# A change to a kernel

A Trainium2 kernel in Tile for eight cores. Each change is traced through the code before it is run; then its result is given, and at the end why.

## The inputs

From the reference program:

~~~python
D_MODEL = 1024
BATCH = 1
SEQ = 512
DEPTH = 2
CTX_LEN = 256
GRID_W = 64
N_MIXERS = 3
E_BRANCH = 2 * D_MODEL
MLA_HEADS = D_MODEL // 64
MLA_NOPE = 128
MLA_ROPE = 64
MLA_V = 128
MLA_WIDTH = MLA_HEADS * MLA_V
MLA_Q_RANK = D_MODEL // 4
MLA_KV_RANK = D_MODEL // 8
MLA_SPLITS = (MLA_Q_RANK, MLA_Q_RANK + MLA_KV_RANK, MLA_Q_RANK + MLA_KV_RANK + MLA_ROPE)
MLA_IN = MLA_Q_RANK + MLA_KV_RANK + MLA_ROPE + MLA_WIDTH
ROPE_BASE = 10000.0
Q_BLOCK = 128
S5_GROUP = 16
S5_GROUPS = E_BRANCH // S5_GROUP
S5_STATE = 64
S5_CHUNK = 128
DT_MIN = 0.001
DT_MAX = 0.1
CONV_WIDTH = 31
CONV_PAD = CONV_WIDTH // 2
DEEPNORM_ALPHA = (2.0 * DEPTH) ** 0.25
DEEPNORM_BETA = (8.0 * DEPTH) ** -0.25
NORM_EPS = 1e-6
kernel_name = "hybrid_mla_s5_conformer_dit_block"
~~~

## The kernel

This version passes the check below. Parts that the changes do not touch are left out, as marked.

~~~python
import math
import numpy as np
import concourse.bass as bass
from concourse import mybir
from concourse.masks import make_identity
BF = mybir.dt.bfloat16
F32 = mybir.dt.float32
ALU = mybir.AluOpType
AF = mybir.ActivationFunctionType
AX = mybir.AxisListType
ALL8 = ("core_a", "core_b", "hbm")
RG = [list(range(8))]
SCALE = 192.0 ** -0.5
ALPHA = 4.0 ** 0.25
EPS = 1e-6
TWO_PI = 2.0 * math.pi * (1.0 - 1e-6)
MAGIC = 1.5 * 2.0 ** 23
WARMA, WARM0, WARMB, WARMC, WARM1, WARM2, WARM3, WARM4 = 0, 8, 4, 1, 3, 5, 2, 1
PUMP_A, PUMP_O, PUMP_Q = ((0, 1, 1), (1, 1, 1), (1, 1, 1), (1, 1, 1), (0, 0, 0), (0, 0, 0)), 1, 2
def input_shard_spec():
    return {
        "x": (None, ALL8, None),
        "ctx": (None, ALL8, None),
        "w_mod": (None, None, ALL8),
        "b_mod": (None, ALL8),
        "mla_w_uq": (None, None, ALL8),
        "mla_w_uk": (None, None, ALL8, None),
        "mla_w_uv": (None, None, ALL8, None),
        "s5_lam_re": (None, None, ALL8, None),
        "s5_lam_im": (None, None, ALL8, None),
        "s5_log_dt": (None, None, ALL8),
        "s5_b_re": (None, None, ALL8, None, None),
        "s5_b_im": (None, None, ALL8, None, None),
        "s5_c_re": (None, None, ALL8, None, None),
        "s5_c_im": (None, None, ALL8, None, None),
        "s5_d": (None, ALL8),
    }
def _rope_tables():
    t = np.arange(512)
    r, c = (t // 64).astype(np.float32), (t % 64).astype(np.float32)
    inv = (np.float32(10000.0) ** (-np.arange(16, dtype=np.float32) / np.float32(16))).astype(np.float32)
    ar, ac = r[:, None] * inv, c[:, None] * inv
    ang = np.concatenate([ar, ar, ac, ac], -1).astype(np.float32)
    return np.cos(ang).astype(np.float32), np.sin(ang).astype(np.float32)
def _constants():
# ... lines 46 to 53 left out
    for h in range(2):
        for cs_, tab in enumerate((cos, sin)):
            qt[64 * h:64 * h + 32, cs_, 0:8] = tab[::64, 0:32].T * SCALE
            qt[64 * h + 32:64 * h + 64, cs_, :] = tab[0:64, 32:64].T * SCALE
# ... lines 58 to 67 left out
LIFE = dict(
    crow=0, bmrow=0, gnb=0, krtab=0, wdn=0, wm0=0, csil=0, crem=0, mmine0=0, xT=0, hf32=0, hh=0, hl=0, ssq=0, sqj=0, rst=0, qk=0,
    rt=0, snd=0, ctab=1, wrot=2, wrope=2, wuq=1, wuk=1, wT=1, wabs=2, qtab=2, wga=1, HA=1, qa=3, qf=3, qp=3, r1=2, r2=2, G=3, ckn=3, oT=3, vT=4, wuv=3,
    pe=3, pt=3, nm=3, sm=3, rs=3, gT=3, VG=4, wm1=3, cs=3, mmine1=3, wout0=4, xp=8, gtb0=4, gr0=4, sel=5, st=4, mv=4, rs0=4, h2s=5,
    lngb=5, gr1=7, us=6, U=7, Vb=6, W=6, Z=6, rta=6, rtb=6, xa0=6, xa1=6, xa2=6, xa3=6,
    X=7, Win=6, CA=7, Tt=7, Ct=6, St=6, dec=6, yg=7, ysn=8, YG0=8, YG1=8, wu=6, wg=8, wgl=8, H2=8, xrow=0, bgrow=8,
    lamr=0, ldt=0, LT=3, y17=3, f17=3, t17=3, m17=3, yk=3, tk=3, s17=3, c17=3, brawr=5, brawi=5, crwr=5, crwi=5, bt=5, drow=5,
)
LIFE.update(rta=6, W=6, Z=6, xa=6, xb=6, Vb0=6, Vb1=6, rta0=6, rta1=6, W0=6, W1=6, Z0=6, Z1=6, xa0=6, xa1=6, xb0=6, xb1=6, Vb00=6, Vb01=6, Vb10=6, Vb11=6, rtb0=6, rtb1=6, rtb2=6, rtb3=6, yg0=7, yg1=7, dI=5, mg0=1, mg1=6, hm=5, xn=5, gr0=2, uT=6, usel=6, xres=8, sel1=8, pw0=5, pw1=5, pw=5, nidb=5, lnrow=1)
LIFE.update(mods1=5, lnT=5, xlat=4, xctx=4, xpl=8, xpc=4, xnl=5, xnc=5, h2l=5, h2c=5, hml=5, hmc=5, msl=8, msc=5, stl=4, stc=4, mvl=4, mvc=4)
LIFE.update({n: 3.5 for n in ("oT", "pe", "pt", "ckn", "wuv", "nm", "sm", "rs", "gT")})
LIFE.update({n: 2 for n in ("y17", "f17", "t17", "yk", "tk", "s17", "c17", "m17")})
for _n in ("Pp", "BB", "CC", "Bbd", "px", "pa", "pb", "dcol", "Kc", "kt0", "kt1"):
    LIFE[_n] = 5
def _life(name):
    return LIFE.get(name, 3 if name.startswith("p_") else 5 if name.startswith("px") else 99)
def _top(name):
    return _life(name) >= 4 and name not in ("wout0", "wout1", "wgl", "H2", "YG0", "YG1", "OG") or name.startswith("p_")
class Arena:
    def __init__(self, pool, size):
        self.pool, self.size, self.placed, self.stage, self.rings = pool, size, [], 0, {}
    def sb(self, shape, dt, name, life=None, top=None):
        if life is None:
            life = _life(name)
        n = 1
        for d in shape[1:]:
            n *= d
        n = -(-n * (4 if dt == F32 else 2) // 32) * 32
        busy = [(o, m) for o, m, b in sorted(self.placed) if b >= self.stage]
        if _top(name) if top is None else top:
            off = self.size - n
            for o, m in sorted(busy, key=lambda e: -(e[0] + e[1])):
                if off < o + m and off + n > o:
                    off = o - n
        else:
            off = 0
            for o, m in busy:
                if off + n > o and off < o + m:
                    off = o + m
        if not (0 <= off and off + n <= self.size):
            ends = [0]
            holes = []
            for o, m in busy + [(self.size, 0)]:
                if o > ends[0]:
                    holes.append((ends[0], o - ends[0]))
                ends[0] = max(ends[0], o + m)
            assert False, (name, n, self.stage, holes)
        self.placed.append((off, n, life))
        return self.pool.tile(shape, dt, name=name, offset=off)
    def tile(self, shape, dt, name, tag=None, bufs=2):
        tag = tag or name
        r = self.rings.setdefault(tag, [0, []])
        if len(r[1]) < bufs:
            r[1].append(self.sb(shape, dt, name=tag if bufs == 1 else f"{tag}{len(r[1])}", life=_life(tag), top=_top(tag)))
        t = r[1][r[0] % bufs]
        r[0] += 1
        return t
def kernel(tc, ins, outs):
    E = mybir.EngineType
    with tc.sbuf_pool(name="const", bufs=1) as cp, tc.psum_pool(name="ps", bufs=2) as ps, \
            tc.tile_pool(name="dram", bufs=1, space=bass.MemoryType.DRAM) as dr, \
            tc.manual_schedule(engines={E.PE, E.DVE, E.Activation, E.Pool, E.SP}):
        _body(tc, ins, outs, cp, ps, dr)
def _body(tc, ins, outs, cp, ps, dr):
    nc = tc.nc
    out = outs[0]
    V, S, P, T = nc.vector, nc.scalar, nc.gpsimd, nc.tensor
# ... lines 135 to 140 left out
    sb = wk.sb
    def psS():
        return ps.tile([128, 1024], F32, name="psS", tag="S", bufs=3)
    def psM(dt=F32):
        return ps.tile([128, 512 if dt == F32 else 1024], dt, name="psM" + ("f" if dt == F32 else "b"), tag="M")
    def after(dma, inst):
        tc.add_manual_dep(dma.ins, inst.ins.name, mybir.DependencyInfo(mybir.DependencyClass.Sync, mybir.DependencyReason.DATA), reason="load order")
        return dma
    def exchange(*pieces, stream=None):
        dsts = [b[0] for p in pieces for b in p]
        with tc.collective(replica_groups=RG, shared_outs=dsts, sems=len(pieces), stream=stream) as cc:
            incs = []
            for sem, piece in zip(cc.sems, pieces):
                inc = 0
                for dst, src, pat, kind in piece:
                    inc += cc.remote_dma_broadcast_einops(dst, src, remote_sem=sem, **{kind: pat})
                incs.append(inc)
            for sem, piece, inc in zip(cc.sems, pieces, incs):
                cc.wait_inc(sem, inc, acquire=[b[0] for b in piece])
    LD = nc.sync.dma_start
    LA = nc.scalar.dma_start
# ... lines 162 to 177 left out
    LA(out=bmrow[:], in_=ins["b_mod"][:, :].rearrange("l (t p) -> (l t) p", p=128))
    LD(out=xrow[0:64, :], in_=ins["x"][0])
    LD(out=xrow[64:96, :], in_=ins["ctx"][0])
    LD(out=cst[:], in_=ct_d[:, :])
    LD(out=ctab[:].rearrange("p a b -> p (a b)"), in_=qt_d[:, :])
    LD(out=wdn[:, 0:4], in_=kpn(ins["mla_w_in"][0, 0:512, 0:448]))
    idb = sb([128, 128], BF, "idb")
    nhalf = sb([128, 1], F32, "nhalf")
    P.memset(nhalf[:], -0.5)
    make_identity(nc, idb[:])
    zero = sb([128, 512], BF, "zero")
    P.memset(zero[:], 0.0)
    idf = sb([128, 128], F32, "idf")
    V.tensor_copy(out=idf[:], in_=idb[:])
    act_t = sb([128, 1], F32, "act_t")
    def act_table(func):
        S.activation(out=act_t[:], in_=nhalf[:], func=func)
    def warm(n, ring=None):
        w = (ring or psM)()
        for _ in range(n):
            T.matmul(w[:, 0:512], zero[:, 0:128], zero[:], start=True, stop=True)
    def rsqrt_eps(o, i, p):
        P.tensor_scalar(out=o, in0=i, scalar1=EPS, scalar2=None, op0=ALU.add)
        P.tensor_tensor(out=o, in0=o, in1=nhalf[0:p, :].to_broadcast([p, o.shape[1]]), op=ALU.pow)
    act_table(AF.Silu)
    csil = sb([16, 128], F32, "csil")
    S.activation(out=csil[:], in_=crow[:], func=AF.Silu)
# ... lines 205 to 208 left out
    V.tensor_copy(out=cs[:, 0, :], in_=pm[:, 0:16])
    V.tensor_tensor(out=crem[:, 0, :], in0=pm[:, 0:16], in1=cs[:, 0, :], op=ALU.subtract)
    V.tensor_copy(out=cs[:, 1, :], in_=crem[:, 0, :])
    V.tensor_tensor(out=cs[:, 2, :], in0=crem[:, 0, :], in1=cs[:, 1, :], op=ALU.subtract)
# ... lines 213 to 215 left out
    V.tensor_copy(out=bmT[:], in_=pmb[:, 0:6])
    box = {}
    prep = s5_prep(nc, tc, locals())
    def run(units, n=1000):
        for _ in range(min(n, len(units))):
            units.pop(0)()
    prep["raw"]()
    warm(WARMA)
    mods, mgs = {}, {}
    def mod_send(l):
        pm = psM()
        for t in range(3):
            for k in range(8):
                T.matmul(pm[:, 6 * t:6 * t + 6], wm[l][:, k, 128 * t:128 * t + 128], cs[:, :, k::8], start=(k == 0), stop=(k == 7))
        mine = sb([128, 3, 2], F32, f"mmine{l}")
        V.tensor_reduce(out=mine[:], in_=pm[:, 0:18].rearrange("p (t s c) -> p t c s", t=3, s=3), axis=AX.X, op=ALU.add)
        i = V.tensor_tensor(out=mine[:], in0=mine[:], in1=bmT[:, 3 * l:3 * l + 3].unsqueeze(2).to_broadcast([128, 3, 2]), op=ALU.add)
        m = sb([128, 24, 2], F32, f"mods{l}")
        exchange([(m[:].rearrange("p (r t) c -> p r (t c)", r=8), mine[:].rearrange("p t c -> p (t c)"), "R p f -> S p R f", "repeat")], stream="m")
        mods[l] = m
        return i
    def mod_recv(l):
        sc1 = sb([128, 8, 2], F32, f"sc1_{l}")
        V.tensor_scalar(out=sc1[:], in0=mods[l][:, 8:16, :], scalar1=1.0, scalar2=None, op0=ALU.add)
        mgs[l] = sb([128, 8, 2], BF, f"mg{l}")
        P.tensor_copy(out=mgs[l][:], in_=mods[l][:, 16:24, :])
        return mods[l], sc1
    sent = mod_send(0)
    after(LD(out=wdn[:, 4:8], in_=kpn(ins["mla_w_in"][0, 512:1024, 0:448])), box.get("gate", sent))
# ... lines 245 to 262 left out
    V.tensor_copy(out=xT[:].rearrange("p k t -> p (k t)"), in_=pxb[:, 0:768])
# ... lines 264 to 275 left out
        S.activation(out=hh[:, sl, :], in_=hf32[:, sl, :], func=AF.Copy)
    for q in range(2):
        sl = slice(4 * q, 4 * q + 4)
        V.tensor_tensor(out=hl[:, sl, :], in0=hf32[:, sl, :], in1=hh[:, sl, :], op=ALU.subtract)
    HA = sb([128, 8, 768], BF, "HA")
# ... lines 281 to 293 left out
    V.tensor_copy(out=wrope[:].rearrange("p k (h n) -> p k h n", h=2), in_=wuq[:].rearrange("p k (h n) -> p k h n", h=2)[:, :, :, 128:192])
# ... lines 295 to 307 left out
        S.activation(out=sqj[:, 0:b - a], in_=pD[0:96, a:b], func=AF.Square, scale=(b - a) ** -0.5, accum_out=ssq[:, c:c + 1])
    for h in range(2):
        V.tensor_copy(out=wT[:, h].rearrange("p a c -> p (a c)"), in_=wtp[h][:, 0:384])
# ... lines 311 to 321 left out
    def gate_rows(l):
        mg = mgs[l]
        pg = psM(BF)
        for k in range(8):
            T.transpose(pg[0:2, 128 * k:128 * k + 128], mg[:, k, :], idb[:])
        gr = sb([2, 1024], BF, f"gr{l}")
        S.activation(out=gr[:], in_=pg[0:2, :], func=AF.Copy)
        return gr
    sel = sb([2, 96], BF, "sel")
    P.tensor_copy(out=sel[:, 0:64], in_=idb[0:2, 0:1].to_broadcast([2, 64]))
    P.tensor_copy(out=sel[:, 64:96], in_=idb[0:2, 1:2].to_broadcast([2, 32]))
# ... lines 333 to 338 left out
    V.tensor_tensor(out=rt[:, 0, :], in0=pD[0:96, 384:448], in1=krtab[:, 0:64], op=ALU.mult)
    V.tensor_tensor(out=rt1[:, :, 0, :], in0=krp[:, :, 1, :], in1=ksn[:, :, 0, :], op=ALU.mult)
    V.tensor_tensor(out=rt1[:, :, 1, :], in0=krp[:, :, 0, :], in1=ksn[:, :, 1, :], op=ALU.mult)
    V.scalar_tensor_tensor(out=qk[:, 0:256], in0=pD[0:96, 0:256], scalar=rst[:, 0:1], in1=gnb[:, 0:256], op0=ALU.mult, op1=ALU.mult)
    V.tensor_tensor(out=qk[:, 384:512].rearrange("p (a b) -> p a b", a=2),
                    in0=rt[:, 0:1, :].to_broadcast([96, 2, 64]), in1=rt[:, 1:2, :].to_broadcast([96, 2, 64]), op=ALU.add)
    V.scalar_tensor_tensor(out=qk[:, 256:384], in0=pD[0:96, 256:384], scalar=rst[:, 1:2], in1=gnb[:, 256:384], op0=ALU.mult, op1=ALU.mult)
    pT = psM()
    snd = sb([128, 4, 2, 96], BF, "snd")
    G = sb([128, 4, 2, 768], BF, "G")
# ... lines 349 to 353 left out
        S.activation(out=snd[:, b0:b0 + 2, 0, :], in_=src, func=AF.Copy)
# ... lines 355 to 364 left out
        S.activation(out=wabs[:, h, :, 0, :], in_=pwv, func=AF.Copy, scale=SCALE)
        V.scalar_tensor_tensor(out=wabs[:, h, :, 1, :], in0=pwv, scalar=SCALE, in1=wabs[:, h, :, 0, :], op0=ALU.mult, op1=ALU.subtract)
# ... lines 367 to 372 left out
    for ri, nm in (("r", "re"), ("i", "im")):
# ... lines 374 to 384 left out
    box.update(Braw=Braw, Crow=Crow, drow=drow)
    xpl = sb([128, 512], F32, "xpl")
# ... lines 387 to 395 left out
    wout0 = sb([128, 16, 1024], BF, "wout0")
# ... lines 397 to 399 left out
    def qtab_fill():
        for g in range(4):
            r = slice(32 * g, 32 * g + 32)
            src = (ctab[r, :, 0:8].unsqueeze(3) if g % 2 == 0 else ctab[r].unsqueeze(2)).to_broadcast([32, 2, 8, 64])
            P.tensor_copy(out=qtab[r], in_=src)
# ... lines 405 to 412 left out
        S.activation(out=gT[:, h, :], in_=pg[:, 0:768], func=AF.Silu)
# ... lines 414 to 423 left out
    S.activation(out=gtb0[:], in_=pg[:, 0:768], func=AF.Copy)
# ... lines 425 to 428 left out
    V.tensor_copy(out=lnT[:], in_=pb[:, 0:16])
# ... lines 430 to 434 left out
    def qproj(h):
        pq.append(psS())
        for i, (wh, gh) in enumerate([(0, 0), (0, 1), (1, 0)]):
            for kt in range(2):
                for lo, hi in ((0, 512), (512, 768)):
                    T.matmul(pq[h][:, lo:hi], wabs[:, h, kt, wh, :], G[:, kt, gh, lo:hi], start=(i == 0 and kt == 0), stop=(i == 2 and kt == 1))
    def qsplit(h):
        S.activation(out=qa[:, h, 0, :], in_=pq[h][:, 0:768], func=AF.Copy)
        V.tensor_tensor(out=qa[:, h, 1, :], in0=pq[h][:, 0:768], in1=qa[:, h, 0, :], op=ALU.subtract)
# ... lines 444 to 463 left out
    V.tensor_tensor(out=r2[:], in0=pr2[:], in1=qtab[:, 1].rearrange("p a b -> p (a b)"), op=ALU.mult)
    V.tensor_tensor(out=r1[:], in0=pr[:, 0:512], in1=qtab[:, 0].rearrange("p a b -> p (a b)"), op=ALU.mult)
    V.tensor_tensor(out=r1[:], in0=r1[:], in1=r2[:], op=ALU.add)
    S.activation(out=qf[:, 0, :], in_=pr[:, 0:768], func=AF.Copy, scale=SCALE)
    S.activation(out=qp[:, 0, :], in_=r1[:], func=AF.Copy)
    V.scalar_tensor_tensor(out=qf[:, 1, :], in0=pr[:, 0:768], scalar=SCALE, in1=qf[:, 0, :], op0=ALU.mult, op1=ALU.subtract)
    V.tensor_tensor(out=qp[:, 1, :], in0=r1[:], in1=qp[:, 0, :], op=ALU.subtract)
    qsplit(1)
    S.activation(out=ckn[:].rearrange("p k c -> p (k c)"), in_=pb[:, 0:768], func=AF.Copy)
# ... lines 473 to 477 left out
    VG = sb([128, 2, 8, 96], BF, "VG")
    pvs = {}
    def vproj(sl, w):
        pvs[w] = pv = psS()
        for h in range(2):
            T.matmul(pv[:, 512 * h:512 * h + w], wuv[:, h, :], oT[:, h, sl], start=True, stop=True)
    def vgate(sl, w, hs):
        V.tensor_tensor(out=vT[:, hs, sl], in0=pvs[w][:].rearrange("p (h t) -> p h t", h=2)[:, hs, 0:w], in1=gT[:, hs, sl], op=ALU.mult)
    def vsend(sl, dst):
        exchange([(VG[:, :, :, dst], vT[:, :, sl].rearrange("p h (s t) -> p h s t", s=8), "R p h S t -> S p h R t", "rearrange")], stream="v")
    LAT, CTX = slice(0, 512), slice(512, 768)
    parts = []
    for nm, m, x_, gt_, pair, tok, dst in (("l", 2, xlat, gtb0[:, 0:512], cst[:, 129:257], slice(0, 64), slice(256, 768)),
                                           ("c", 4, xctx, gtb0[:, 512:768], cst[:, 289:417], slice(64, 96), slice(0, 256))):
        n, w = 1024 // m, 128 // m
        parts.append(dict(nm=nm, m=m, n=n, w=w, x=x_, gt=gt_, pair=pair, tok=tok, dst=dst, c=len(parts), J=n // 128))
    lat, con = parts
    def project(q, k0, k1):
        n, w = q["n"], q["w"]
        if k0 == 0:
            q["po"] = psS()
        po = q["po"]
        for k in range(k0, k1):
            h, r = k // 8, k % 8
            for i in range(q["m"]):
                T.matmul(po[w * i:w * i + w, 0:n], VG[:, h, r, q["tok"]], wout0[:, 2 * r + h, n * i:n * i + n],
                         start=(k == 0), stop=(k == 15), skip_group_check=True, tile_position=(0, w * i))
    tiles = [dict(qs=slice(128 * qi, 128 * qi + 128), blk=((slice(128 * qi, 128 * qi + 128), 0, 0, 512), (slice(128 * qi, 128 * qi + 128), 512, 512, 256)), w=768, j=1)
             for qi in range(4)]
    tiles.append(dict(qs=CTX, blk=((slice(512, 640), 0, 512, 256), (slice(640, 768), 512, 512, 256)), w=256, j=2))
    def qk_nope(t, h):
        for qs, c, k0, n in t["blk"]:
            po, ks = t["S"][h][:, c:c + n], slice(k0, k0 + n)
            T.matmul(po, qa[:, h, 0, qs], G[:, 2, 0, ks], start=True, stop=False)
            T.matmul(po, qa[:, h, 0, qs], G[:, 2, 1, ks], start=False, stop=False)
            T.matmul(po, qa[:, h, 1, qs], G[:, 2, 0, ks], start=False, stop=False)
    def qk_rope(t):
        for qs, c, k0, n in t["blk"]:
            qr = qp if k0 == 0 else qf
            for i, (a, b) in enumerate(((0, 0), (0, 1), (1, 0))):
                for h in range(2):
                    hp = slice(64 * h, 64 * h + 64)
                    T.matmul(t["S"][h][:, c:c + n], qr[hp, a, qs], G[hp, 3, b, k0:k0 + n], start=False, stop=(i == 2))
    def tbuf(t):
        t["pe"] = wk.tile([128, 2, 768], BF, name="pe", tag="pe", bufs=3)
        t["nm"] = wk.tile([128, 2, 2], F32, name="nm", tag="nm", bufs=3)
        t["sm"] = wk.tile([128, 2, 2], F32, name="sm", tag="sm", bufs=3)
        t["rs"] = wk.tile([128, 2, 2], F32, name="rs", tag="rs", bufs=3)
    def tmax(t, hs=(0, 1)):
        w, j = t["w"], t["j"]
        for h in hs:
            src = t["S"][h][:, 0:768].unsqueeze(1) if j == 1 else t["S"][h][:].rearrange("p (j k) -> p j k", j=2)[:, :, 0:w]
            V.tensor_reduce(out=t["nm"][:, h, 0:j], in_=src, axis=AX.X, op=ALU.max, negate=True)
    def texp(t, h):
        w = t["w"]
        for j in range(t["j"]):
            S.activation(out=t["pe"][:, h, w * j:w * j + w], in_=t["S"][h][:, 512 * j:512 * j + w], func=AF.Exp, bias=t["nm"][:, h, j:j + 1], scale=1.0,
                         accum_out=t["sm"][:, h, j:j + 1])
    def tnorm(t, h):
        w, j = t["w"], t["j"]
        V.reciprocal(out=t["rs"][:, h, 0:j], in_=t["sm"][:, h, 0:j])
        for i in range(j):
            p = t["pe"][:, h, w * i:w * i + w]
            V.tensor_scalar(out=p, in0=p, scalar1=t["rs"][:, h, i:i + 1], scalar2=None, op0=ALU.mult)
    def trans(t, mid=None):
        w, nj = t["w"], t["j"]
        n = w * nj
        t["pt"] = pt = wk.tile([128, 2, 768], BF, name="pt", tag="pt", bufs=2)
        for h in range(2):
            pb = psM(BF)
            for kt in range(w // 128):
                for j in range(nj):
                    o = 128 * (nj * kt + j)
                    T.transpose(pb[:, o:o + 128], t["pe"][:, h, w * j + 128 * kt:w * j + 128 * kt + 128], idb[:])
            if h == 0:
                V.tensor_copy(out=pt[:, h, 0:n], in_=pb[:, 0:n])
                if mid:
                    mid()
            else:
                S.activation(out=pt[:, h, 0:n], in_=pb[:, 0:n], func=AF.Copy)
    def pv_(t):
        po = psM()
        nk, nq = t["w"] // 128, 128 * t["j"]
        for kt in range(nk):
            T.matmul(po[:, 0:2 * nq], ckn[:, 6 - nk + kt, :], t["pt"][:, :, nq * kt:nq * kt + nq], start=(kt == 0), stop=(kt == nk - 1))
        S.activation(out=oT[:, :, t["qs"]], in_=po[:, 0:2 * nq].rearrange("p (h q) -> p h q", h=2), func=AF.Copy)
    for i in range(5):
        cur = tiles[i]
        prv = tiles[i - 1] if i else None
        cur["S"] = [psS()]
        qk_nope(cur, 0)
        if i == 0:
            run(prep["work"], PUMP_O)
        cur["S"].append(psS())
        qk_nope(cur, 1)
        run(prep["work"], PUMP_A[i][0])
        if prv:
            tnorm(prv, 0)
            tnorm(prv, 1)
        qk_rope(cur)
        run(prep["work"], PUMP_A[i][1])
        if i >= 2 and i < 4:
            pv_(tiles[i - 2])
# ... lines 581 to 588 left out
            trans(prv)
        if i == 0:
            mod_send(1)
        run(prep["work"], PUMP_A[i][2])
        if i < 2:
            prep["px"][2 * i + 4]()
            prep["px"][2 * i + 5]()
        if i == 2:
            prep["pool_pw"].pop(0)(P)
    HEAD, TAIL = slice(0, 384), slice(384, 512)
    tmax(cur, (0,))
    trans(prv, mid=lambda: tmax(cur, (1,)))
    pv_(tiles[2])
    texp(cur, 0)
    pv_(tiles[3])
    texp(cur, 1)
    vproj(HEAD, 384)
    for h in range(2):
        vgate(HEAD, 384, slice(h, h + 1))
    tnorm(cur, 0)
    vproj(TAIL, 128)
    vgate(TAIL, 128, slice(0, 2))
    vsend(LAT, slice(0, 64))
    tnorm(cur, 1)
    wk.stage = 3.5
    prep["taps_mm"](0)
    prep["pool_pw"].pop(0)(P)
    warm(WARM1, psS)
    trans(cur)
    prep["taps_mm"](1)
    warm(WARM3, psS)
    pv_(cur)
    prep["skip_gain"]()
    vproj(CTX, 256)
    vgate(CTX, 256, slice(0, 2))
    vsend(CTX, slice(64, 96))
    for j0 in range(2):
        prep["taps_out"](j0)
    warm(WARM4, psS)
    project(lat, 0, 16)
    prep["scan_cos"]()
    m1, sc1 = mod_recv(1)
    Am = sb([128, 8, 2], F32, "Am")
    Bm = sb([128, 8, 2], F32, "Bm")
    V.tensor_tensor(out=Am[:], in0=sc1[:], in1=lnT[:, 0:8].unsqueeze(2).to_broadcast([128, 8, 2]), op=ALU.mult)
    V.tensor_tensor(out=Bm[:], in0=sc1[:], in1=lnT[:, 8:16].unsqueeze(2).to_broadcast([128, 8, 2]), op=ALU.mult)
    V.tensor_tensor(out=Bm[:], in0=Bm[:], in1=m1[:, 0:8, :], op=ALU.add)
    wk.stage = 4
    wu = sb([128, 8, 256], BF, "wu")
    LD(out=wu[:], in_=kpn(ins["s5_w_in"][0, :, bass.ds(pid * 256, 256)]))
    prep["tt_load"]()
    prep["pool_pw"].pop(0)(P)
    run(prep["work"], 4)
    H2 = sb([128, 8, 768], BF, "H2")
    def gated(q):
        q["xp"] = xpl if q is lat else sb([128, q["n"]], F32, "xp" + q["nm"])
        V.tensor_tensor(out=q["xp"][:], in0=q["po"][:, 0:q["n"]], in1=q["gt"], op=ALU.mult)
    def moments(q):
        xp, mv = q["xp"], sb([128, 2], F32, "mv" + q["nm"])
        q["mv"] = mv
        V.scalar_tensor_tensor(out=xp[:], in0=q["x"][:], scalar=ALPHA, in1=xp[:], op0=ALU.mult, op1=ALU.add)
        q["st"] = st = sb([128, 6], F32, "st" + q["nm"])
        V.bn_stats(out=st[:], in_=xp[:])
    def spread(q):
        mv = q["mv"]
        V.bn_aggr(out=mv[:], in_=q["st"][:])
        V.scalar_tensor_tensor(out=mv[:, 1:2], in0=mv[:, 0:1], scalar=mv[:, 0:1], in1=mv[:, 1:2], op0=ALU.mult, op1=ALU.add)
    def pair_up(q):
        q["pst"] = psM()
        T.matmul(q["pst"][:, 0:2], q["pair"], q["mv"][:], start=True, stop=True)
    def rstd(q):
        q["ms"] = ms = sb([128, 4], F32, "ms" + q["nm"])
        V.tensor_copy(out=ms[:, 0:2], in_=q["pst"][:, 0:2])
        V.scalar_tensor_tensor(out=ms[:, 2:3], in0=ms[:, 0:1], scalar=ms[:, 0:1], in1=ms[:, 1:2], op0=ALU.mult, op1=ALU.subtract)
        V.tensor_scalar(out=ms[:, 2:3], in0=ms[:, 2:3], scalar1=-1.0, scalar2=EPS, op0=ALU.mult, op1=ALU.add)
        P.tensor_tensor(out=ms[:, 3:4], in0=ms[:, 2:3], in1=nhalf[:], op=ALU.pow)
    def normed(q):
        q["xn"] = sb([128, q["n"]], BF, "xn" + q["nm"])
        V.tensor_scalar(out=q["xn"][:], in0=q["xp"][:], scalar1=q["ms"][:, 0:1], scalar2=q["ms"][:, 3:4], op0=ALU.subtract, op1=ALU.mult)
        q["h2"] = sb([128, q["J"], q["m"], q["w"]], BF, "h2" + q["nm"])
    hpieces = []
    def modulate(q, j0):
        n, w, J, m, c = q["n"], q["w"], q["J"], q["m"], q["c"]
        kv = lambda t: t[:].rearrange("p (i j) c -> p j i c", i=m)[:, j0:j0 + 2, :, c:c + 1].to_broadcast([128, 2, m, w])
        ph = psM(BF)
        for j in range(2):
            T.transpose(ph[:, 128 * j:128 * j + 128], q["xn"][:, 128 * (j0 + j):128 * (j0 + j) + 128], idb[:])
        phv = ph[:, 0:256].rearrange("p (j i t) -> p j i t", j=2, i=m)
        if j0 == 0:
            hm = sb([128, 2, m, w], F32, "hm" + q["nm"])
            V.tensor_tensor(out=hm[:], in0=phv, in1=kv(Am), op=ALU.mult)
            V.tensor_tensor(out=q["h2"][:, 0:2], in0=hm[:], in1=kv(Bm), op=ALU.add)
        else:
            for j in range(2):
                for i in range(m):
                    k = J * i + j0 + j
                    S.activation(out=q["h2"][:, j0 + j, i, :], in_=phv[:, j, i, :], func=AF.Identity, scale=Am[:, k, c:c + 1], bias=Bm[:, k, c:c + 1])
        dst = H2[:, m * j0:m * j0 + 2 * m, q["dst"]]
        hpieces.append([(dst.rearrange("p k (r t) -> p k r t", r=8), q["h2"][:, j0:j0 + 2].rearrange("p j i t -> p (j i) t"), "R p k t -> S p k R t", "repeat")])
    project(con, 0, 16)
    gated(lat)
    moments(lat)
    spread(lat)
    pair_up(lat)
    run(prep["win_p"], 1)
    gated(con)
    rstd(lat)
    moments(con)
    normed(lat)
    spread(con)
    pair_up(con)
    rstd(con)
    modulate(lat, 0)
    modulate(lat, 2)
    normed(con)
    modulate(con, 0)
    exchange(*hpieces, stream="g")
    msl = lat["ms"]
    run(prep["work"])
    run(prep["win_p"], PUMP_Q)
    warm(WARM2, psS)
    wk.stage = 5
    wg = sb([128, 8, 256], BF, "wg")
    wgl = sb([128, 16, 512], BF, "wgl")
    bgrow = sb([4, 128], BF, "bgrow")
    lnh = sb([128, 4, 512], BF, "lnh")
    for l in range(2):
        for i, nm in enumerate(("ln_g", "ln_b")):
            for h in range(2):
                LD(out=lnh[64 * h:64 * h + 64, 2 * l + i, :], in_=ins[nm][l:l + 1, 512 * h:512 * h + 512].to_broadcast([64, 512]))
    LD(out=bgrow[0:2, :], in_=ins["s5_b_glu"][0, bass.ds(pid * 256, 256)].rearrange("(k p) -> k p", p=128))
    LD(out=bgrow[2:4, :], in_=ins["s5_b_glu"][0, bass.ds(pid * 256 + 2048, 256)].rearrange("(k p) -> k p", p=128))
    LD(out=wg[:], in_=kpn(ins["s5_w_in"][0, :, bass.ds(pid * 256 + 2048, 256)]))
    for q in range(4):
        rows = slice(512 * q, 512 * q + 512)
        LD(out=wgl[:, 4 * q:4 * q + 4, 0:256], in_=kpn(ins["s5_w_glu"][0, rows, bass.ds(pid * 256, 256)]))
        LD(out=wgl[:, 4 * q:4 * q + 4, 256:512], in_=kpn(ins["s5_w_glu"][0, rows, bass.ds(pid * 256 + 2048, 256)]))
# ... lines 726 to 729 left out
        P.tensor_copy(out=usel[:, w, :].rearrange("p (s x) -> p s x", x=144)[:, :, 0:16], in_=cst[:, 257 + 16 * w:273 + 16 * w].unsqueeze(1).to_broadcast([128, 8, 16]))
    sel1 = sb([2, 128], BF, "sel1")
    P.tensor_copy(out=sel1[:], in_=idb[0:2, 0:1].to_broadcast([2, 128]))
    wk.stage = 6
    s5_main(nc, tc, locals(), box)
def s5_prep(nc, tc, L):
    V, S, P, T = nc.vector, nc.scalar, nc.gpsimd, nc.tensor
    sb, wk, psM, psS = L["sb"], L["wk"], L["psM"], L["psS"]
    idb, cst, lamr, ldt, box = (L[k] for k in ("idb", "cst", "lamr", "ldt", "box"))
    LD, dr = L["LD"], L["dr"]
    act_table = L["act_table"]
    g = {}
    def w1(shape, dt, name):
        return wk.tile(shape, dt, name=name, tag=name, bufs=1)
    def n16(nm):
        g[nm] = w1([128, 16], F32, "p_" + nm)
        return g[nm]
    tt_ = lambda o, a, b, op: P.tensor_tensor(out=o, in0=a, in1=b, op=op)
    def reduce_turns(o, y, t):
        V.tensor_scalar(out=t, in0=y, scalar1=MAGIC, scalar2=MAGIC, op0=ALU.add, op1=ALU.subtract)
        V.tensor_tensor(out=o, in0=y, in1=t, op=ALU.subtract)
    def raw():
        P.tensor_copy(out=lamr[64:96, :], in_=ldt[64:96, :].to_broadcast([32, 64]))
        act_table(AF.Exp)
        pb = psM(BF)
        for h in range(2):
# ... lines 756 to 761 left out
        V.tensor_scalar(out=lr[:], in0=LT[:, 0, :], scalar1=-1e-4, scalar2=None, op0=ALU.min)
        S.activation(out=dt[:], in_=LT[:, 2, :], func=AF.Exp)
# ... lines 764 to 766 left out
        V.scalar_tensor_tensor(out=tt[:], in0=LT[:, 1, :], scalar=1.0 / (2.0 * math.pi), in1=dt[:], op0=ALU.mult, op1=ALU.mult)
        reduce_turns(f[:], tt[:], tmp[:])
        ea, th, sn, sh2, cs = (n16(s) for s in ("ea", "th", "sn", "sh2", "cs"))
        y17, f17, t17, m17, s17, c17 = (w1([128, 16, 17], F32, s) for s in ("y17", "f17", "t17", "m17", "s17", "c17"))
        g.update(y17=y17, f17=f17, t17=t17, m17=m17, s17=s17, c17=c17)
        j17 = cst[:, 96:113].unsqueeze(1).to_broadcast([128, 16, 17])
        S.activation(out=th[:], in_=da[:], func=AF.Tanh, scale=0.5)
        S.activation(out=ea[:], in_=da[:], func=AF.Exp)
        P.tensor_tensor(out=m17[:], in0=da[:].unsqueeze(2).to_broadcast([128, 16, 17]), in1=j17, op=ALU.mult)
        P.tensor_tensor(out=y17[:], in0=f[:].unsqueeze(2).to_broadcast([128, 16, 17]), in1=j17, op=ALU.mult)
        S.activation(out=m17[:], in_=m17[:], func=AF.Exp)
        act_table(AF.Silu)
        S.activation(out=sn[:], in_=f[:], func=AF.Sin, scale=TWO_PI)
        S.activation(out=sh2[:], in_=f[:], func=AF.Sin, scale=TWO_PI / 2)
# ... lines 781 to 821 left out
    def factor():
# ... lines 823 to 839 left out
        for ri, (a1, a2, op) in enumerate((("r", "i", ALU.subtract), ("i", "r", ALU.add))):
# ... lines 841 to 843 left out
            for h in range(2):
                P.tensor_copy(out=Bbd[64 * h:64 * h + 64, ri, :, h, :], in_=BB[64 * h:64 * h + 64, ri])
    def scan_cos():
        tk = g["tk"]
        P.tensor_tensor(out=tk[:], in0=tk[:], in1=tk[:], op=ALU.mult)
        P.tensor_scalar(out=box["Ct"][:].rearrange("p d (g k) -> p (d g) k", k=48), in0=tk[:], scalar1=-2.0, scalar2=1.0, op0=ALU.mult, op1=ALU.add)
# ... lines 850 to 864 left out
    def powers_wide(d, hg, a):
        def f():
            t = w1([128, 4, 17, 16], BF, f"px{d}{hg}{a}")
            g0 = 8 * d + 4 * hg
            S.activation(out=t[:], in_=g["Pp"][:, a, g0:g0 + 4, :].unsqueeze(3).to_broadcast([128, 4, 17, 16]), func=AF.Copy)
            Px.setdefault((d, hg), []).append(t)
        return f
    px = [powers_wide(d, hg, a) for d, hg in blocks for a in range(2)]
    def ca_first(d, hg, ri, c):
        def f():
            if "CA" not in box:
                box["CA"] = sb([128, 2, 2, 8, 17, 16], BF, "CA")
            CC = g["CC"]
            cb = CC[:, c, 128 * d + 64 * hg:128 * d + 64 * hg + 64].rearrange("p (g o) -> p g o", g=4).unsqueeze(2).to_broadcast([128, 4, 17, 16])
            g["ta"] = wk.tile([128, 4, 17, 16], BF, name="pa", tag="pa", bufs=3)
            V.tensor_tensor(out=g["ta"][:], in0=Px[d, hg][0][:], in1=cb, op=ALU.mult)
        return f
    def ca_second(d, hg, ri, c):
        def f():
            CC, ta = g["CC"], g["ta"]
            cb = CC[:, c, 128 * d + 64 * hg:128 * d + 64 * hg + 64].rearrange("p (g o) -> p g o", g=4).unsqueeze(2).to_broadcast([128, 4, 17, 16])
            tb = wk.tile([128, 4, 17, 16], BF, name="pb", tag="pb", bufs=3)
            V.tensor_tensor(out=tb[:], in0=Px[d, hg][1][:], in1=cb, op=ALU.mult)
            for h2 in range(2):
                g2 = slice(2 * h2, 2 * h2 + 2)
                P.tensor_tensor(out=box["CA"][:, d, ri, 4 * hg + 2 * h2:4 * hg + 2 * h2 + 2], in0=ta[:, g2], in1=tb[:, g2], op=ALU.add)
        return f
# ... lines 892 to 895 left out
    def skip_gain():
        drow = box["drow"]
        pb = psM(BF)
        T.transpose(pb[:, 0:2], drow[:], idb[0:2, 0:2])
        dcol = w1([128, 2], F32, "dcol")
        V.tensor_copy(out=dcol[:], in_=pb[:, 0:2])
        g["dI"] = w1([128, 2, 16], F32, "dI")
        for j in range(2):
            V.tensor_scalar(out=g["dI"][:, j, :], in0=cst[:, 113:129], scalar1=dcol[:, j:j + 1], scalar2=None, op0=ALU.mult)
        g["Kc"] = w1([128, 2, 31, 16], BF, "Kc")
        g["kd"] = dr.tile([8, 2, 16, 496], BF, name="kd")
    def taps_mm(j0):
        CA, Bbd = box["CA"], g["Bbd"]
        g["pk", j0] = pk = psS()
        for d in range(2):
            for ri in range(2):
                for q in range(4):
                    gp = 2 * q + j0
                    T.matmul(pk[32 * q:32 * q + 32, 256 * d:256 * d + 256],
                             Bbd[:, ri, 8 * d + gp].rearrange("p a i -> p (a i)"),
                             CA[:, d, ri, gp, 0:16, :].rearrange("p t o -> p (t o)"),
                             start=(ri == 0), stop=(ri == 1), tile_position=(0, 32 * q))
    def taps_out(j0):
        dI, Kc, kd, pk = g["dI"], g["Kc"], g["kd"], g["pk", j0]
        k0 = pk[:, 0:256].rearrange("p (l o) -> p l o", o=16)
        k1 = pk[:, 256:512].rearrange("p (l o) -> p l o", o=16)
        S.activation(out=Kc[:, j0, 16:31, :], in_=k0[:, 1:16, :], func=AF.Copy)
        S.activation(out=Kc[:, j0, 14::-1, :], in_=k1[:, 1:16, :], func=AF.Copy)
        kt = w1([128, 2, 16], F32, f"kt{j0}")
        S.activation(out=kt[:], in_=pk[:, 0:512].rearrange("p (d l o) -> p d l o", d=2, o=16)[:, :, 0, :], func=AF.Copy)
        P.tensor_tensor(out=kt[:, 0, :], in0=kt[:, 0, :], in1=dI[:, j0, :], op=ALU.add)
        P.tensor_tensor(out=Kc[:, j0, 15, :], in0=kt[:, 0, :], in1=kt[:, 1, :], op=ALU.add)
        LD(out=kd[:, j0], in_=Kc[:, j0].rearrange("p l o -> p (l o)"))
    def tt_load():
        kd = g["kd"]
        box["Tt"] = Tt = sb([128, 2, 16, 256], BF, "Tt")
        kv = kd[:].rearrange("q j i w -> i (q j) w")
        for tau in range(16):
            s, sbk = tau % 8, tau // 8
            w0 = 16 * (15 - tau)
            LD(out=Tt[16 * s:16 * s + 16, sbk], in_=kv[:, :, w0:w0 + 256])
    win_v, win_p = [], []
    def win_unit(d, hg, ri):
        a1, a2 = (0, 1) if ri == 0 else (1, 0)
        key = (d, hg, ri)
        def prod(i, a):
            def f(E=V):
                if "Win" not in box:
                    box["Win"] = sb([128, 2, 2, 2, 8, 128], BF, "Win")
                    g["nidb"] = w1([128, 128], BF, "nidb")
                    V.tensor_scalar(out=g["nidb"][:], in0=idb[:], scalar1=-1.0, scalar2=None, op0=ALU.mult)
                BB = g["BB"]
                px = Px[d, hg][i]
                px = px[:, :, 15::-1, :] if d == 0 else px[:, :, 0:16, :]
                t = wk.tile([128, 4, 16, 16], BF, name=f"pw{i}", tag=f"pw{i}", bufs=8)
                g[key, i] = t
                E.tensor_tensor(out=t[:], in0=px, in1=BB[:, a, 8 * d + 4 * hg:8 * d + 4 * hg + 4, :].unsqueeze(2).to_broadcast([128, 4, 16, 16]), op=ALU.mult)
            return f
        def comb():
            def f(E=S):
                ta, tb = g[key, 0], g[key, 1]
                pw = psS()
                for sbk in range(2):
                    for q in range(4):
                        o = 512 * sbk + 128 * q
                        for t_, i_ in ((ta, idb), (tb, g["nidb"] if ri == 0 else idb)):
                            T.matmul(pw[:, o:o + 128], t_[:, q, 8 * sbk:8 * sbk + 8, :].rearrange("p s i -> p (s i)"), i_[:],
                                     start=(t_ is ta), stop=(t_ is tb))
                dst = box["Win"][:, d, ri, :, 4 * hg:4 * hg + 4].rearrange("p s g c -> p s (g c)")
                src = pw[:].rearrange("p (s x) -> p s x", s=2)
                if E is V:
                    V.tensor_copy(out=dst, in_=src)
                else:
                    S.activation(out=dst, in_=src, func=AF.Copy)
            return f
        win_v.extend([prod(0, a1), prod(1, a2)])
        win_p.append(comb())
    for d, hg in blocks:
        for ri in range(2):
            win_unit(d, hg, ri)
    work = ca + win_v[0:4] + win_v[6:15]
    pool_pw = win_v[4:6] + win_v[15:16]
    return dict(px=px, raw=raw, scan_angles=scan_angles, chunk_angles=chunk_angles, skip_gain=skip_gain, powers=powers, factor=factor, c_mat=c_mat, taps_mm=taps_mm, taps_out=taps_out,
                work=work, pool_pw=pool_pw, win_p=win_p, tt_load=tt_load, scan_cos=scan_cos)
def s5_main(nc, tc, L, pr):
    V, S, P, T = nc.vector, nc.scalar, nc.gpsimd, nc.tensor
    sb, wk, psM, psS = L["sb"], L["wk"], L["psM"], L["psS"]
    idb, idf, cst, H2, wu, wg, wgl, bgrow = (L[k] for k in ("idb", "idf", "cst", "H2", "wu", "wg", "wgl", "bgrow"))
    xres, msl, gate_rows, sel1, lnh, out, warm, act_table, nhalf = (L[k] for k in ("xpl", "msl", "gate_rows", "sel1", "lnh", "out", "warm", "act_table", "nhalf"))
    exchange, LD, after, ins, usel = (L[k] for k in ("exchange", "LD", "after", "ins", "usel"))
    Win, CA, Tt, Ct, St, dec = (pr[k] for k in ("Win", "CA", "Tt", "Ct", "St", "dec"))
    YG = [sb([128, 8, 512], BF, f"YG{h}") for h in range(2)]
    uT = sb([128, 2, 768], BF, "uT")
    U = sb([128, 16, 128], BF, "U")
    pus = [psM() for _ in range(2)]
    combs = L["prep"]["win_p"]
    for ks in (range(0, 4), range(4, 8)):
        for b in range(2):
            for k in ks:
                T.matmul(pus[b][:], wu[:, 4 * (k % 2) + k // 2, 128 * b:128 * b + 128], H2[:, k, 256:768], start=(k == 0), stop=(k == 7))
    pc = psS()
    for b in range(2):
        for k in range(8):
# ... lines 999 to 1001 left out
    S.activation(out=uT[:, :, 0:256], in_=pc[:, 0:512].rearrange("p (b t) -> p b t", b=2), func=AF.Copy)
    combs.pop(0)(S)
    wout1 = [sb([128, 4, 1024], BF, f"wout1{q}", top=False) for q in range(4)]
    for hf in range(8):
        t = LD(out=wout1[hf // 2][:, 2 * (hf % 2):2 * (hf % 2) + 2, :], in_=ins["s5_w_out"][0, 256 * hf:256 * hf + 256, :].rearrange("(k p) n -> p k n", p=128))
        if hf == 0:
            after(t, arrived)
    pU2 = [psS(), psS()]
    pU = [pU2[i][:, 512 * j:512 * j + 512] for i in range(2) for j in range(2)]
    def select(b):
        for w in range(2):
            for s in range(8):
                for r in range(4):
                    rows = slice(32 * r, 32 * r + 32)
                    T.matmul(pU[r][:, 192 * b + 96 * w:192 * b + 96 * w + 96], usel[rows, w, 128 * s:128 * s + 128], uT[rows, b, s::8],
                             start=(s == 0), stop=(s == 7), tile_position=(32 * r, 0))
        for r in range(4):
            dst = U[:].rearrange("p (b r w) m -> p b r w m", b=2, r=4)[:, b, r, :, 0:96]
            src = pU[r][:, 192 * b:192 * b + 192].rearrange("p (w m) -> p w m", w=2)
            if r < 2 and b == 0:
                V.tensor_copy(out=dst, in_=src)
            else:
                S.activation(out=dst, in_=src, func=AF.Copy)
        P.tensor_copy(out=U[:, 8 * b:8 * b + 8, 96:128], in_=U[:, 8 * b:8 * b + 8, 0:32])
    def gidx(gp, par):
        return 4 * (gp // 2) + 2 * par + (gp % 2)
    X = sb([128, 2, 2, 8, 32], BF, "X")
# ... lines 1029 to 1052 left out
    def gate(b):
        pg = psS()
        for k in range(8):
            T.matmul(pg[:, 0:512], wg[:, 4 * (k % 2) + k // 2, 128 * b:128 * b + 128], H2[:, k, 256:768], start=(k == 0), stop=(k == 7))
        th = wk.tile([128, 512], BF, name="gth", tag="gth", bufs=2)
        gq = wk.tile([128, 512], BF, name="gq", tag="gq", bufs=2)
        S.activation(out=th[:], in_=pg[:, 0:512], func=AF.Tanh, scale=0.5)
        S.activation(out=gq[:], in_=pg[:, 0:512], func=AF.Copy, scale=0.25)
        ths.append(th)
        gqs.append(gq)
    def toeplitz(h):
        pY = psM()
        pYs.append(pY)
        for qq in range(2):
            for j0 in range(2):
                for sbk in range(2):
                    for par in range(2):
                        g = 4 * (2 * h + qq) + 2 * par + j0
                        c = 32 * (2 * qq + par)
                        T.matmul(pY[c:c + 32, 256 * j0:256 * j0 + 256], U[:, g, 32 + sbk:96:2], Tt[:, sbk, g, :],
                                 start=(j0 == 0 and sbk == 0), stop=False, skip_group_check=True, tile_position=(0, c))
    rot = {}
    def rotate(h, E):
        rot[h] = sb([128, 2, 2, 192], BF, f"rtb{h}")
        E.tensor_tensor(out=rot[h][:], in0=Vbs[h][:, :, ::-1, :], in1=St[:, :, :, 192 * h:192 * h + 192], op=ALU.mult)
    def scan(h):
        cols = slice(192 * h, 192 * h + 192)
        r = lambda nm: wk.tile([128, 2, 2, 192], BF, name=nm, tag=nm, bufs=1)
        a0, W, Z = r("rta"), r("W"), r("Z")
        x0, x1 = (wk.tile([128, 2, 2, 4, 32], BF, name=nm, tag=nm, bufs=1) for nm in ("xa", "xb"))
# ... lines 1083 to 1114 left out
    def send(h):
        V.transpose(out=ysn[:, h, :].rearrange("p (n t) -> p t n", t=16), in_=ygs[h][:].rearrange("p t j o -> p t (j o)"))
# ... lines 1117 to 1154 left out
    ZG = sb([128, 2, 8, 64], BF, "ZG")
    def zcols(m, lo, hi):
        if m == 3:
            return pzd[:, lo:hi] if hi <= 256 else pza[:, 512 + lo - 256:512 + hi - 256]
        return (pza, pzb, pzc)[m][:, lo:hi]
    def glu(m, Tt_, lo, hi, **kw):
        for r in range(8):
            T.matmul(zcols(m, lo, hi), wgl[:, 2 * r + Tt_, 128 * m:128 * m + 128], YG[Tt_][:, r, lo:hi],
                     start=(Tt_ == 0 and r == 0 and (lo == 0 or (m == 3 and lo == 256))), stop=(Tt_ == 1 and r == 7), skip_group_check=True)
# ... lines 1164 to 1169 left out
    for b in range(2):
        th = wk.tile([128, 512], BF, name="zth", tag="zth", bufs=2)
        za = wk.tile([128, 512], BF, name="za", tag="za", bufs=2)
# ... lines 1173 to 1203 left out
    OG = sb([128, 8, 512], BF, "OG")
# ... lines 1205 to 1216 left out
~~~

## The check

Each version is built for the chip and then run in the instruction-level simulator with its race detector on. The run must end, and the outputs must be finite and agree with the reference within bounds. A version can fail by a data race, a semaphore race, a deadlock, NaN or inf, wrong values, a read of memory that it has not written, or a refusal by the build. The simulator fills memory that was never written with NaN and refuses most reads of bytes that still belong to an earlier tile. Tile gives a tile its slot at its first write; tiles of one tag take their slots in the order in which the code first writes them, while other ready work may be reordered; a deadlock over slots is found when the kernel is built.

## Change 1, to the kernel above

~~~diff
--- before.py
+++ after.py
@@ -15,7 +15,7 @@
 EPS = 1e-6
 TWO_PI = 2.0 * math.pi * (1.0 - 1e-6)
 MAGIC = 1.5 * 2.0 ** 23
-WARMA, WARM0, WARMB, WARMC, WARM1, WARM2, WARM3, WARM4 = 0, 8, 4, 1, 3, 5, 2, 1
+WARMA, WARM0, WARMB, WARMC, WARM1, WARM2, WARM3, WARM4 = 0, 8, 4, 1, 6, 4, 2, 1
 PUMP_A, PUMP_O, PUMP_Q = ((0, 1, 1), (1, 1, 1), (1, 1, 1), (1, 1, 1), (0, 0, 0), (0, 0, 0)), 1, 2
 def input_shard_spec():
     return {
@@ -76,7 +76,7 @@
 LIFE.update(rta=6, W=6, Z=6, xa=6, xb=6, Vb0=6, Vb1=6, rta0=6, rta1=6, W0=6, W1=6, Z0=6, Z1=6, xa0=6, xa1=6, xb0=6, xb1=6, Vb00=6, Vb01=6, Vb10=6, Vb11=6, rtb0=6, rtb1=6, rtb2=6, rtb3=6, yg0=7, yg1=7, dI=5, mg0=1, mg1=6, hm=5, xn=5, gr0=2, uT=6, usel=6, xres=8, sel1=8, pw0=5, pw1=5, pw=5, nidb=5, lnrow=1)
 LIFE.update(mods1=5, lnT=5, xlat=4, xctx=4, xpl=8, xpc=4, xnl=5, xnc=5, h2l=5, h2c=5, hml=5, hmc=5, msl=8, msc=5, stl=4, stc=4, mvl=4, mvc=4)
 LIFE.update({n: 3.5 for n in ("oT", "pe", "pt", "ckn", "wuv", "nm", "sm", "rs", "gT")})
-LIFE.update({n: 2 for n in ("y17", "f17", "t17", "yk", "tk", "s17", "c17", "m17")})
+LIFE.update({n: 2 for n in ("y17", "f17", "t17", "yk", "s17", "c17", "m17")})
 for _n in ("Pp", "BB", "CC", "Bbd", "px", "pa", "pb", "dcol", "Kc", "kt0", "kt1"):
     LIFE[_n] = 5
 def _life(name):
@@ -184,6 +184,8 @@
     idb = sb([128, 128], BF, "idb")
     nhalf = sb([128, 1], F32, "nhalf")
     P.memset(nhalf[:], -0.5)
+    eps = sb([128, 1], F32, "eps")
+    P.memset(eps[:], EPS)
     make_identity(nc, idb[:])
     zero = sb([128, 512], BF, "zero")
     P.memset(zero[:], 0.0)
@@ -191,7 +193,7 @@
     V.tensor_copy(out=idf[:], in_=idb[:])
     act_t = sb([128, 1], F32, "act_t")
     def act_table(func):
-        S.activation(out=act_t[:], in_=nhalf[:], func=func)
+        S.activation(out=act_t[:], in_=eps[:], func=func)
     def warm(n, ring=None):
         w = (ring or psM)()
         for _ in range(n):
@@ -492,15 +494,14 @@
         n, w = 1024 // m, 128 // m
         parts.append(dict(nm=nm, m=m, n=n, w=w, x=x_, gt=gt_, pair=pair, tok=tok, dst=dst, c=len(parts), J=n // 128))
     lat, con = parts
-    def project(q, k0, k1):
+    def project(q, k0, k1, c0, c1):
         n, w = q["n"], q["w"]
-        if k0 == 0:
-            q["po"] = psS()
-        po = q["po"]
+        po = psS()
+        q.setdefault("po", []).append((po, c0, c1))
         for k in range(k0, k1):
             h, r = k // 8, k % 8
             for i in range(q["m"]):
-                T.matmul(po[w * i:w * i + w, 0:n], VG[:, h, r, q["tok"]], wout0[:, 2 * r + h, n * i:n * i + n],
+                T.matmul(po[w * i:w * i + w, 0:c1 - c0], VG[:, h, r, q["tok"]], wout0[:, 2 * r + h, n * i + c0:n * i + c1],
                          start=(k == 0), stop=(k == 15), skip_group_check=True, tile_position=(0, w * i))
     tiles = [dict(qs=slice(128 * qi, 128 * qi + 128), blk=((slice(128 * qi, 128 * qi + 128), 0, 0, 512), (slice(128 * qi, 128 * qi + 128), 512, 512, 256)), w=768, j=1)
              for qi in range(4)]
@@ -595,6 +596,8 @@
             prep["px"][2 * i + 5]()
         if i == 2:
             prep["pool_pw"].pop(0)(P)
+        if i == 3:
+            prep["scan_cos"]()
     HEAD, TAIL = slice(0, 384), slice(384, 512)
     tmax(cur, (0,))
     trans(prv, mid=lambda: tmax(cur, (1,)))
@@ -625,8 +628,8 @@
     for j0 in range(2):
         prep["taps_out"](j0)
     warm(WARM4, psS)
-    project(lat, 0, 16)
-    prep["scan_cos"]()
+    project(lat, 0, 16, 0, 256)
+    project(lat, 0, 16, 256, 512)
     m1, sc1 = mod_recv(1)
     Am = sb([128, 8, 2], F32, "Am")
     Bm = sb([128, 8, 2], F32, "Bm")
@@ -637,21 +640,21 @@
     wu = sb([128, 8, 256], BF, "wu")
     LD(out=wu[:], in_=kpn(ins["s5_w_in"][0, :, bass.ds(pid * 256, 256)]))
     prep["tt_load"]()
-    prep["pool_pw"].pop(0)(P)
+    for f in prep["pool_pw"]:
+        f(P)
     run(prep["work"], 4)
     H2 = sb([128, 8, 768], BF, "H2")
     def gated(q):
-        q["xp"] = xpl if q is lat else sb([128, q["n"]], F32, "xp" + q["nm"])
-        V.tensor_tensor(out=q["xp"][:], in0=q["po"][:, 0:q["n"]], in1=q["gt"], op=ALU.mult)
-    def moments(q):
-        xp, mv = q["xp"], sb([128, 2], F32, "mv" + q["nm"])
-        q["mv"] = mv
-        V.scalar_tensor_tensor(out=xp[:], in0=q["x"][:], scalar=ALPHA, in1=xp[:], op0=ALU.mult, op1=ALU.add)
-        q["st"] = st = sb([128, 6], F32, "st" + q["nm"])
-        V.bn_stats(out=st[:], in_=xp[:])
+        q["xp"] = xp = xpl if q is lat else sb([128, q["n"]], F32, "xp" + q["nm"])
+        q["st"] = st = sb([128, len(q["po"]), 6], F32, "st" + q["nm"])
+        for i, (po, c0, c1) in enumerate(q["po"]):
+            c = slice(c0, c1)
+            V.tensor_tensor(out=xp[:, c], in0=po[:, 0:c1 - c0], in1=q["gt"][:, c], op=ALU.mult)
+            V.scalar_tensor_tensor(out=xp[:, c], in0=q["x"][:, c], scalar=ALPHA, in1=xp[:, c], op0=ALU.mult, op1=ALU.add)
+            V.bn_stats(out=st[:, i, :], in_=xp[:, c])
     def spread(q):
-        mv = q["mv"]
-        V.bn_aggr(out=mv[:], in_=q["st"][:])
+        q["mv"] = mv = sb([128, 2], F32, "mv" + q["nm"])
+        V.bn_aggr(out=mv[:], in_=q["st"][:].rearrange("p a b -> p (a b)"))
         V.scalar_tensor_tensor(out=mv[:, 1:2], in0=mv[:, 0:1], scalar=mv[:, 0:1], in1=mv[:, 1:2], op0=ALU.mult, op1=ALU.add)
     def pair_up(q):
         q["pst"] = psM()
@@ -660,9 +663,9 @@
         q["ms"] = ms = sb([128, 4], F32, "ms" + q["nm"])
         V.tensor_copy(out=ms[:, 0:2], in_=q["pst"][:, 0:2])
         V.scalar_tensor_tensor(out=ms[:, 2:3], in0=ms[:, 0:1], scalar=ms[:, 0:1], in1=ms[:, 1:2], op0=ALU.mult, op1=ALU.subtract)
-        V.tensor_scalar(out=ms[:, 2:3], in0=ms[:, 2:3], scalar1=-1.0, scalar2=EPS, op0=ALU.mult, op1=ALU.add)
-        P.tensor_tensor(out=ms[:, 3:4], in0=ms[:, 2:3], in1=nhalf[:], op=ALU.pow)
+        S.activation(out=ms[:, 3:4], in_=ms[:, 2:3], func=AF.Sqrt, scale=-1.0, bias=eps[:])
     def normed(q):
+        V.reciprocal(out=q["ms"][:, 3:4], in_=q["ms"][:, 3:4])
         q["xn"] = sb([128, q["n"]], BF, "xn" + q["nm"])
         V.tensor_scalar(out=q["xn"][:], in0=q["xp"][:], scalar1=q["ms"][:, 0:1], scalar2=q["ms"][:, 3:4], op0=ALU.subtract, op1=ALU.mult)
         q["h2"] = sb([128, q["J"], q["m"], q["w"]], BF, "h2" + q["nm"])
@@ -685,27 +688,26 @@
                     S.activation(out=q["h2"][:, j0 + j, i, :], in_=phv[:, j, i, :], func=AF.Identity, scale=Am[:, k, c:c + 1], bias=Bm[:, k, c:c + 1])
         dst = H2[:, m * j0:m * j0 + 2 * m, q["dst"]]
         hpieces.append([(dst.rearrange("p k (r t) -> p k r t", r=8), q["h2"][:, j0:j0 + 2].rearrange("p j i t -> p (j i) t"), "R p k t -> S p k R t", "repeat")])
-    project(con, 0, 16)
+    act_table(AF.Sqrt)
+    project(con, 0, 16, 0, 256)
     gated(lat)
-    moments(lat)
     spread(lat)
     pair_up(lat)
     run(prep["win_p"], 1)
+    rstd(lat)
     gated(con)
-    rstd(lat)
-    moments(con)
     normed(lat)
+    modulate(lat, 0)
+    modulate(lat, 2)
     spread(con)
     pair_up(con)
     rstd(con)
-    modulate(lat, 0)
-    modulate(lat, 2)
     normed(con)
     modulate(con, 0)
+    run(prep["win_p"], PUMP_Q)
     exchange(*hpieces, stream="g")
     msl = lat["ms"]
     run(prep["work"])
-    run(prep["win_p"], PUMP_Q)
     warm(WARM2, psS)
     wk.stage = 5
     wg = sb([128, 8, 256], BF, "wg")
@@ -973,8 +975,8 @@
     for d, hg in blocks:
         for ri in range(2):
             win_unit(d, hg, ri)
-    work = ca + win_v[0:4] + win_v[6:15]
-    pool_pw = win_v[4:6] + win_v[15:16]
+    work = ca + win_v[0:4] + win_v[6:8] + win_v[12:16]
+    pool_pw = win_v[4:6] + win_v[8:12]
     return dict(px=px, raw=raw, scan_angles=scan_angles, chunk_angles=chunk_angles, skip_gain=skip_gain, powers=powers, factor=factor, c_mat=c_mat, taps_mm=taps_mm, taps_out=taps_out,
                 work=work, pool_pw=pool_pw, win_p=win_p, tt_load=tt_load, scan_cos=scan_cos)
 def s5_main(nc, tc, L, pr):
~~~

### Trace

Step 1. The hunks in order.
- WARM1 goes 3→6 and WARM2 5→4. Only matmul counts in psS warm tiles change.
- `tk` leaves the life-2 update, so the earlier `tk=3` holds.
- New const-like tile `eps` [128,1] F32, filled by Pool. `act_table` reads `eps` instead of `nhalf`.
- `project` takes a column range, one psS tile per call, and appends `(po, c0, c1)`.
- `scan_cos` moves from after `project(lat)` to loop trip i == 3.
- lat is projected as two 256-column pieces. con keeps one.
- `pool_pw` is drained by a loop, and its contents and `work` are re-split.
- `gated` absorbs `moments`; `st` gains a piece dimension; `mv` is allocated in `spread`.
- `rstd` uses ScalarE Sqrt, and `normed` starts with a reciprocal.
- The tail is reordered, and `run(prep["win_p"], PUMP_Q)` moves ahead of the exchange and of `run(prep["work"])`.

Step 2. `eps`. Is it written before its first read? `P.memset(eps[:], EPS)` precedes the first `act_table(AF.Silu)`, and the ScalarE read gets its wait from Tile. The life defaults to 99, so the arena never reuses those bytes. With `nhalf` the new `act_table(AF.Sqrt)` would have computed the root of -0.5; with `eps` it computes about 1e-3, which is finite. `nhalf` is still defined for `rsqrt_eps` and for `s5_main`.

Step 3. `tk` and `scan_cos`. At i == 3 the printed stage setting to 3.5 has not happened, so the stage is at most 3 and life 3 satisfies `b >= self.stage`; no tile placed up to then can take `tk`'s bytes. From `k=48` and 16 (d g) rows, `tk` is 768 F32, 3072 bytes. It stays reserved through stage 3, a small growth whose total cannot be formed from the printed lines.

Step 4. Does `box["Ct"]` exist at i == 3? Its allocation is left out. Every line between the end of the attention loop and the old call site is printed and none creates it, so it is made by the loop's hidden lines or earlier. The hidden block in the loop lies before `trans(prv)`, ahead of the new call within the trip. Only a creation conditional on i == 4 would break this; no printed line suggests it. The body is two Pool ops on SBUF, legal there, with the in-place dependency on `tk` tracked by Tile.

Step 5. Work split. `win_v` has 4 blocks × 2 ri × 2 = 16 units. `work` now holds win_v 0–3, 6, 7, 12–15; `pool_pw` holds 4, 5, 8–11. Each index appears once. Pops: i == 2 runs 4, stage 3.5 runs 5, the loop runs 8, 9, 10, 11. Iterating leaves the list non-empty, but no printed line uses it again.
Ring tags `pw0` and `pw1` have bufs=8 and 8 tiles each, so a new order causes no reuse. `nidb` and `Win` are still created by whichever `prod` runs first.

Step 6. Do `win_p[1]` and `win_p[2]` now run before their products are emitted? They need win_v 2, 3 and 4, 5. Units 4 and 5 ran on Pool. For 2 and 3: `taps_mm` reads all of `CA` for both d, both ri, every gp at stage 3.5, so all `ca` units were popped before that. `run(prep["work"], 4)` therefore reaches at least win_v[0:4]. `g[key, 0]` and `g[key, 1]` exist for units 0–2. The later combs run in `s5_main`, after `run(prep["work"])` empties the rest.

Step 7. `Px` for win_v 8–11. These belong to the third block in `blocks`. The last `px` pairs, 4 to 7, run at i < 2, before the drain. The Pool products have both inputs in SBUF and write SBUF.

Step 8. PSUM for `project`. lat has m=2, w=64, n=512. Piece 0 writes `po[0:64, 0:256]` and `po[64:128, 0:256]` from weight columns 0:256 and 512:768. Piece 1, in its own tile, uses 256:512 and 768:1024. con has m=4, w=32, columns 256·i to 256·i+256. Each output is 1 KiB inside one bank. Does one `start` clear another group? The Trainium skill's PSUM page says a first matmul clears bits in its bank over the quadrants it writes; the i slices occupy different quadrants and the pieces different tiles, so none is lost.

Step 9. psS slots: three. lat0, lat1 and con may hold all of them. The next writer is `win_p[0]`, whose slot waits on a reader of those three. On VectorE `gated(lat)` comes first, needing only lat0 and lat1, and TensorE has issued con and `pair_up(lat)` before `win_p[0]`. Could TensorE stall ahead of those reads? Earlier holders are the taps tiles (read by `taps_out` on ScalarE), the CTX `vproj` tile (read by `vgate`) and the warm tile; all those readers are emitted before lat0 and need only earlier matmuls. No cycle.

Step 10. psM slots: two. Order is pst lat, ph(lat,0), ph(lat,2), pst con, ph(con,0). ph(lat,2) can take pst lat's slot, read by the `tensor_copy` in `rstd(lat)`. pst con can take ph(lat,0)'s slot, read by VectorE's `hm` product, which stands before `spread(con)` in VectorE order. ph(con,0) then needs either ph(lat,2), read by ScalarE, or pst con, read in `rstd(con)`.
ScalarE order is `win_p[0]` copy, Sqrt lat, four-plus Identity ops, Sqrt con. The copy needs matmuls that TensorE issues before the transposes, so Sqrt lat is reached, then reciprocal, `xn`, transposes. It drains.

Step 11. Statistics. lat: `st` [128,2,6], each `bn_stats` covers 256 columns and writes `st[:, i, :]`; both are written before `bn_aggr` reads the flattened 12. con gives 6, as before. The pieces are equal, so aggregation gives the 512-column mean and variance. `xp` columns are written by slice before they are read, and `mv` is fully written before its second column is updated.

Step 12. `ms[:,2:3]` is mean² − E[x²], i.e. −var. Sqrt with scale −1 and bias `eps` gives sqrt(var + 1e-6); the reciprocal in `normed` yields the old value. The ScalarE page gives `func(scale * in + bias)` with a [128,1] pointer bias, which fits. `msl` column 3 is inverted before `s5_main`. Column 2 now holds −var rather than var + eps; whether a hidden line of `s5_main` reads it is unseen.
The simulated Sqrt error is small against bf16 `xn`.

Step 13. Exchange. `hpieces` is appended lat 0, lat 2, con 0, the former order, so the three semaphores pair with the same pieces. Each `h2` half is written before its broadcast, on VectorE or ScalarE, both tracked.

Step 14. Weighing. No fault was closed as certain. Residual risks: arena placement with `tk` held longer and allocation order shifted (a build refusal), the hidden `Ct` creation, and hidden uses of `msl`. The riskiest new access is the early `win_p` read of products, closed by `run(prep["work"], 4)` after a complete `CA`. The forecast is a pass.

Verdict before the run: it passes the check (chance of passing: 81 in 100).

### Result

The version passed the check.

## Why change 1 passed

A near version deadlocked:

~~~text
concourse.bass_interp.DeadlockException: Deadlock detected!
Tile Win_880 (needed by I-1339, InstActivation from kernel.py::970) is waiting for a slot of tag 'offset=56896 bytes=16384 bufs=1 align_bytes=32' of pool 'const' (bufs=1); live tiles on the bytes of that tag's free slots: tk_295.
If tiles on the same bytes must be live at the same time, give one of them other bytes, for example with offset= or a larger ring window.
Core 0, ins I-1343, InstActivation from kernel.py::664 deadlocked waiting for instruction I-1339, InstActivation from kernel.py::970 to start in instruction I-1343
[cut]
~~~

From that version to this one:

~~~diff
--- before.py
+++ after.py
@@ -77,5 +77,5 @@
 LIFE.update(mods1=5, lnT=5, xlat=4, xctx=4, xpl=8, xpc=4, xnl=5, xnc=5, h2l=5, h2c=5, hml=5, hmc=5, msl=8, msc=5, stl=4, stc=4, mvl=4, mvc=4)
 LIFE.update({n: 3.5 for n in ("oT", "pe", "pt", "ckn", "wuv", "nm", "sm", "rs", "gT")})
-LIFE.update({n: 2 for n in ("y17", "f17", "t17", "yk", "tk", "s17", "c17", "m17")})
+LIFE.update({n: 2 for n in ("y17", "f17", "t17", "yk", "s17", "c17", "m17")})
 for _n in ("Pp", "BB", "CC", "Bbd", "px", "pa", "pb", "dcol", "Kc", "kt0", "kt1"):
     LIFE[_n] = 5
@@ -194,5 +194,5 @@
     act_t = sb([128, 1], F32, "act_t")
     def act_table(func):
-        S.activation(out=act_t[:], in_=nhalf[:], func=func)
+        S.activation(out=act_t[:], in_=eps[:], func=func)
     def warm(n, ring=None):
         w = (ring or psM)()
@@ -597,4 +597,6 @@
         if i == 2:
             prep["pool_pw"].pop(0)(P)
+        if i == 3:
+            prep["scan_cos"]()
     HEAD, TAIL = slice(0, 384), slice(384, 512)
     tmax(cur, (0,))
@@ -707,5 +709,4 @@
     msl = lat["ms"]
     run(prep["work"])
-    prep["scan_cos"]()
     warm(WARM2, psS)
     wk.stage = 5
~~~

The place that could most easily have broken is the life of `tk`. The arena reuses the bytes of any tile whose life is below the current stage, and Tile gives the new tile those bytes only once the old tile's last reader is done. With `tk` in the life-2 update, `Win`, first placed by a `prod` unit during the attention loop, could be laid over `tk`. The near version had that life and called `scan_cos`, the reader of `tk`, after `run(prep["work"])`, behind the tail.

The message names it: `Win_880` waits for bytes on which `tk_295` is live, and I-1343, an activation, stands behind I-1339, the ScalarE activation that needs `Win`. `scan_cos` runs on Pool in program order, so Pool work ahead of it that waited on the blocked ScalarE, such as the exchange's sends of `h2` if Pool issues them, likely closed the cycle; the message is cut there.

This version drops `"tk"` from that list, so `tk=3` holds and `busy` keeps its bytes through stage 3. It also calls `prep["scan_cos"]()` at `i == 3`, before `wk.stage = 3.5`, so a tile placed later over those bytes waits only for Pool work already issued. The rule is the arena's code plus the message. Which of the two edits alone would do is not run. The `act_table` edit has no part in the message.

On a chip. No chip run of this version is shown, and a pass in the simulator leaves that open.

The trace in hindsight. The forecast was right. Step 3 decided it, though it treated the longer life mainly as a space matter; it never said that a shorter life would let a tile such as `Win` wait on `tk`. Its size, 16 × 48 × 4 = 3072 bytes, recounts correctly if `tk` is F32, which no printed line shows.

Step 9 stands: `win_p[0]` needs one of the three slots, and `gated(lat)` reads lat0 and lat1 before the `pair_up(lat)` that TensorE issues ahead of it.

Step 10 is incomplete in "The copy needs matmuls that TensorE issues before the transposes, so Sqrt lat is reached": that copy is also the first write of `Win`, so it needs the slot of `Win` too. In the near version this copy is the activation that stalls, with the Sqrt behind it; here it does not stall, because `tk` no longer lies under `Win`.

Steps 4 and 12 rested on left-out lines for `Ct` and for `msl`; the pass settles both for the simulator, and the arena placement doubt of step 14 too.

To carry over. When a tile's last reader is moved in a kernel with hand-set lifetimes, compare its life with the stage at that reader, and check that no tile placed on its bytes is needed by work queued ahead of that reader.
